# Expert sweep: PSUM chunking chosen per token group, with the accumulator additions interleaved into the Vector engine's loop body

A Trainium2 kernel in raw Bass, reviewed for correctness before it was run.

## The reference

~~~python
import math
import jax, jax.numpy as jnp
from jax import lax
import numpy as np
D_MODEL = 1024
BATCH = 1
SEQ = 1024
DEPTH = 1
DEC_BATCH = 8
DEC_SEQ = 1
PAST_LEN = 8192
PAGE_SIZE = 128
H_MLSTM = 4
DK_MLSTM = D_MODEL // 8
DV_MLSTM = D_MODEL // 8
W_MLSTM = H_MLSTM * DV_MLSTM
H_RET = 4
DK_RET = D_MODEL // 8
DV_RET = D_MODEL // 8
W_RET = H_RET * DV_RET
MIX_WIDTH = W_MLSTM + W_RET
CHUNK = 128
ROPE_BASE = 10000.0
EPS = 1e-6
PEER_HEADS = 8
PEER_NKEYS = 128
PEER_EXPERTS = PEER_NKEYS * PEER_NKEYS
PEER_QDIM = 256
PEER_HALF = PEER_QDIM // 2
PEER_TOPK = 16
PEER_BLOCK = 128
OFF_MQ = 0
OFF_MK = OFF_MQ + H_MLSTM * DK_MLSTM
OFF_MV = OFF_MK + H_MLSTM * DK_MLSTM
OFF_MO = OFF_MV + W_MLSTM
OFF_MI = OFF_MO + W_MLSTM
OFF_MF = OFF_MI + H_MLSTM
OFF_RQ = OFF_MF + H_MLSTM
OFF_RK = OFF_RQ + H_RET * DK_RET
OFF_RV = OFF_RK + H_RET * DK_RET
OFF_RG = OFF_RV + W_RET
PROJ_WIDTH = OFF_RG + W_RET
kernel_name = 'hymba_mlstm_retention_peer_step'
def rmsnorm(x, g):
    xf = x.astype(jnp.float32)
    y = xf * lax.rsqrt(jnp.mean(xf * xf, axis=-1, keepdims=True) + EPS)
    return (y * g.astype(jnp.float32)).astype(x.dtype)
def head_norm(h, g, n_heads):
    B, L, W = h.shape
    hh = h.reshape(B, L, n_heads, W // n_heads)
    mu = jnp.mean(hh, axis=-1, keepdims=True)
    var = jnp.mean(jnp.square(hh - mu), axis=-1, keepdims=True)
    hh = (hh - mu) * lax.rsqrt(var + EPS)
    return hh.reshape(B, L, W) * g.astype(jnp.float32)
def rotary(t, pos):
    d = t.shape[-1]
    half = d // 2
    inv = jnp.power(ROPE_BASE, -jnp.arange(half, dtype=jnp.float32) * (2.0 / d))
    ang = pos[:, None, :, None].astype(jnp.float32) * inv
    c, s = jnp.cos(ang), jnp.sin(ang)
    t1, t2 = t[..., :half], t[..., half:]
    return jnp.concatenate([t1 * c - t2 * s, t1 * s + t2 * c], axis=-1)
def to_chunks(t, c):
    B, H, L = t.shape[:3]
    return jnp.moveaxis(t.reshape(B, H, L // c, c, *t.shape[3:]), 2, 0)
def from_chunks(t):
    nC, B, H, c = t.shape[:4]
    return jnp.moveaxis(t, 0, 2).reshape(B, H, nC * c, *t.shape[4:])
def mlstm_chunkwise(q, k, v, ig, lf, C0, n0, m0, c):
    causal = jnp.tril(jnp.ones((c, c), dtype=bool))
    def step(carry, inp):
        C, n, m = carry
        qc, kc, vc, ic, fc = inp
        b = jnp.cumsum(fc, axis=-1)
        d_intra = jnp.where(causal, b[..., :, None] - b[..., None, :] + ic[..., None, :], -jnp.inf)
        d_inter = b + m[..., None]
        m_t = jnp.maximum(d_inter, jnp.max(d_intra, axis=-1))
        w_inter = jnp.exp(d_inter - m_t)
        s = jnp.einsum('bhtd,bhjd->bhtj', qc, kc) * jnp.exp(d_intra - m_t[..., None])
        num = w_inter[..., None] * jnp.einsum('bhtd,bhde->bhte', qc, C) + jnp.einsum('bhtj,bhje->bhte', s, vc)
        den = w_inter * jnp.einsum('bhtd,bhd->bht', qc, n) + jnp.sum(s, axis=-1)
        h = num / jnp.maximum(jnp.abs(den), jnp.exp(-m_t))[..., None]
        b_last = b[..., -1]
        m_new = m_t[..., -1]
        a = jnp.exp(b_last[..., None] - b + ic - m_new[..., None])
        decay = jnp.exp(b_last + m - m_new)
        ka = kc * a[..., None]
        C = decay[..., None, None] * C + jnp.einsum('bhjd,bhje->bhde', ka, vc)
        n = decay[..., None] * n + jnp.sum(ka, axis=2)
        return (C, n, m_new), h
    (C, n, m), h = lax.scan(step, (C0, n0, m0),
                            (to_chunks(q, c), to_chunks(k, c), to_chunks(v, c), to_chunks(ig, c), to_chunks(lf, c)))
    return from_chunks(h), C, n, m
def retention_chunkwise(q, k, v, S0, c):
    H = q.shape[1]
    lg = jnp.log1p(-jnp.power(2.0, -5.0 - jnp.arange(H, dtype=jnp.float32)))
    idx = jnp.arange(c, dtype=jnp.float32)
    diff = idx[:, None] - idx[None, :]
    dmat = jnp.where(diff >= 0, jnp.exp(jnp.maximum(diff, 0.0) * lg[:, None, None]), 0.0)
    q_dec = jnp.exp((idx + 1.0) * lg[:, None])[..., None]
    k_dec = jnp.exp((c - 1.0 - idx) * lg[:, None])[..., None]
    chunk_dec = jnp.exp(c * lg)[:, None, None]
    def step(S, inp):
        qc, kc, vc = inp
        inner = jnp.einsum('bhtj,bhje->bhte', jnp.einsum('bhtd,bhjd->bhtj', qc, kc) * dmat, vc)
        cross = jnp.einsum('bhtd,bhde->bhte', qc, S) * q_dec
        S = chunk_dec * S + jnp.einsum('bhjd,bhje->bhde', kc * k_dec, vc)
        return S, inner + cross
    S, o = lax.scan(step, S0, (to_chunks(q, c), to_chunks(k, c), to_chunks(v, c)))
    return from_chunks(o), S
def peer_ffn(x, w_query, sub_keys, u_tab, v_tab):
    T, D = x.shape
    q = (x @ w_query).reshape(T, PEER_HEADS, 2, PEER_HALF)
    s = jnp.einsum('thpd,hpkd->thpk', q, sub_keys).astype(jnp.float32)
    s1, i1 = lax.top_k(s[:, :, 0], PEER_TOPK)
    s2, i2 = lax.top_k(s[:, :, 1], PEER_TOPK)
    n_cand = PEER_TOPK * PEER_TOPK
    cand_s = (s1[..., :, None] + s2[..., None, :]).reshape(T, PEER_HEADS, n_cand)
    cand_i = (i1[..., :, None] * PEER_NKEYS + i2[..., None, :]).reshape(T, PEER_HEADS, n_cand)
    top_s, top_pos = lax.top_k(cand_s, PEER_TOPK)
    e_idx = jnp.take_along_axis(cand_i, top_pos, axis=-1)
    gate = jax.nn.softmax(top_s, axis=-1)
    blk = math.gcd(T, PEER_BLOCK)
    nb = T // blk
    def block(args):
        xb, eb, gb = args
        a = jax.nn.gelu(jnp.einsum('thkd,td->thk', u_tab[eb], xb).astype(jnp.float32), approximate=False)
        return jnp.einsum('thk,thkd->td', (gb * a).astype(v_tab.dtype), v_tab[eb])
    out = lax.map(block, (x.reshape(nb, blk, D),
                          e_idx.reshape(nb, blk, PEER_HEADS, PEER_TOPK),
                          gate.reshape(nb, blk, PEER_HEADS, PEER_TOPK)))
    return out.reshape(T, D).astype(x.dtype)
def decoder_layer(x, pos0, C0, n0, m0, S0, rms_mix_g, w_in, b_ig, b_fg, norm_m_g, norm_r_g,
                  w_out, rms_ffn_g, w_query, sub_keys, peer_u, peer_v):
    B, L, D = x.shape
    f32 = jnp.float32
    xn = rmsnorm(x, rms_mix_g)
    p = (xn @ w_in).astype(f32)
    def heads(lo, nh, d):
        return p[..., lo:lo + nh * d].reshape(B, L, nh, d).transpose(0, 2, 1, 3)
    mq = heads(OFF_MQ, H_MLSTM, DK_MLSTM)
    mk = heads(OFF_MK, H_MLSTM, DK_MLSTM) * (DK_MLSTM ** -0.5)
    mv = heads(OFF_MV, H_MLSTM, DV_MLSTM)
    mo = jax.nn.sigmoid(p[..., OFF_MO:OFF_MO + W_MLSTM])
    ig = (p[..., OFF_MI:OFF_MI + H_MLSTM] + b_ig.astype(f32)).transpose(0, 2, 1)
    lf = jax.nn.log_sigmoid(p[..., OFF_MF:OFF_MF + H_MLSTM] + b_fg.astype(f32)).transpose(0, 2, 1)
    pos = pos0[:, None] + jnp.arange(L, dtype=jnp.int32)[None, :]
    rq = rotary(heads(OFF_RQ, H_RET, DK_RET), pos)
    rk = rotary(heads(OFF_RK, H_RET, DK_RET), pos) * (DK_RET ** -0.5)
    rv = heads(OFF_RV, H_RET, DV_RET)
    rg = p[..., OFF_RG:OFF_RG + W_RET]
    c = math.gcd(L, CHUNK)
    hm, C, n, m = mlstm_chunkwise(mq, mk, mv, ig, lf, C0.astype(f32), n0.astype(f32), m0.astype(f32), c)
    hr, S = retention_chunkwise(rq, rk, rv, S0.astype(f32), c)
    hm = hm.transpose(0, 2, 1, 3).reshape(B, L, W_MLSTM)
    hr = hr.transpose(0, 2, 1, 3).reshape(B, L, W_RET)
    mix = jnp.concatenate([mo * head_norm(hm, norm_m_g, H_MLSTM),
                           jax.nn.silu(rg) * head_norm(hr, norm_r_g, H_RET)], axis=-1)
    x = x + (mix.astype(x.dtype) @ w_out)
    hn = rmsnorm(x, rms_ffn_g)
    x = x + peer_ffn(hn.reshape(B * L, D), w_query, sub_keys, peer_u, peer_v).reshape(B, L, D)
    return x, C.astype(C0.dtype), n.astype(n0.dtype), m.astype(m0.dtype), S.astype(S0.dtype)
def setup_inputs(seed: int = 0) -> dict:
    key = jax.random.key(seed)
    ks = jax.random.split(key, 20)
    nrm = jax.random.normal
    f32 = jnp.float32
    return {
        'x_prompt': nrm(ks[0], (BATCH, SEQ, D_MODEL), f32),
        'x_sample': nrm(ks[1], (DEC_BATCH, DEC_SEQ, D_MODEL), f32),
        'state_mlstm_C': 0.1 * nrm(ks[2], (DEPTH, DEC_BATCH, H_MLSTM, DK_MLSTM, DV_MLSTM), f32),
        'state_mlstm_n': 0.1 * nrm(ks[3], (DEPTH, DEC_BATCH, H_MLSTM, DK_MLSTM), f32),
        'state_mlstm_m': nrm(ks[4], (DEPTH, DEC_BATCH, H_MLSTM), f32),
        'state_ret_S': nrm(ks[5], (DEPTH, DEC_BATCH, H_RET, DK_RET, DV_RET), f32),
        'pos_sample': jnp.full((DEC_BATCH,), PAST_LEN, dtype=jnp.int32),
        'rms_mix_g': 1.0 + 0.02 * nrm(ks[6], (DEPTH, D_MODEL), f32),
        'w_in': nrm(ks[7], (DEPTH, D_MODEL, PROJ_WIDTH), f32) * D_MODEL ** -0.5,
        'b_igate': 0.1 * nrm(ks[8], (DEPTH, H_MLSTM), f32),
        'b_fgate': jnp.linspace(3.0, 6.0, H_MLSTM, dtype=f32)[None, :] + 0.01 * nrm(ks[9], (DEPTH, H_MLSTM), f32),
        'norm_mlstm_g': 1.0 + 0.02 * nrm(ks[10], (DEPTH, W_MLSTM), f32),
        'norm_ret_g': 1.0 + 0.02 * nrm(ks[11], (DEPTH, W_RET), f32),
        'w_out': nrm(ks[12], (DEPTH, MIX_WIDTH, D_MODEL), f32) * MIX_WIDTH ** -0.5,
        'rms_ffn_g': 1.0 + 0.02 * nrm(ks[13], (DEPTH, D_MODEL), f32),
        'w_query': nrm(ks[14], (DEPTH, D_MODEL, PEER_HEADS * PEER_QDIM), f32) * D_MODEL ** -0.5,
        'sub_keys': nrm(ks[15], (DEPTH, PEER_HEADS, 2, PEER_NKEYS, PEER_HALF), f32) * PEER_HALF ** -0.5,
        'peer_u': nrm(ks[16], (DEPTH, PEER_EXPERTS, D_MODEL), f32) * D_MODEL ** -0.5,
        'peer_v': nrm(ks[17], (DEPTH, PEER_EXPERTS, D_MODEL), f32) * PEER_HEADS ** -0.5,
        'rms_final_g': 1.0 + 0.02 * nrm(ks[18], (D_MODEL,), f32),
    }
def reference(x_prompt, x_sample, state_mlstm_C, state_mlstm_n, state_mlstm_m, state_ret_S, pos_sample,
              rms_mix_g, w_in, b_igate, b_fgate, norm_mlstm_g, norm_ret_g, w_out, rms_ffn_g,
              w_query, sub_keys, peer_u, peer_v, rms_final_g):
    hp, hs = x_prompt, x_sample
    Bp = x_prompt.shape[0]
    sd = state_mlstm_C.dtype
    pos_prompt = jnp.zeros((Bp,), jnp.int32)
    pC, pn, pm, pS, sC, sn, sm, sS = [], [], [], [], [], [], [], []
    for l in range(DEPTH):
        w = (rms_mix_g[l], w_in[l], b_igate[l], b_fgate[l], norm_mlstm_g[l], norm_ret_g[l], w_out[l],
             rms_ffn_g[l], w_query[l], sub_keys[l], peer_u[l], peer_v[l])
        zC = jnp.zeros((Bp, H_MLSTM, DK_MLSTM, DV_MLSTM), sd)
        zn = jnp.zeros((Bp, H_MLSTM, DK_MLSTM), sd)
        zm = jnp.zeros((Bp, H_MLSTM), sd)
        zS = jnp.zeros((Bp, H_RET, DK_RET, DV_RET), state_ret_S.dtype)
        hp, C, n, m, S = decoder_layer(hp, pos_prompt, zC, zn, zm, zS, *w)
        pC.append(C); pn.append(n); pm.append(m); pS.append(S)
        hs, C, n, m, S = decoder_layer(hs, pos_sample, state_mlstm_C[l], state_mlstm_n[l], state_mlstm_m[l],
                                       state_ret_S[l], *w)
        sC.append(C); sn.append(n); sm.append(m); sS.append(S)
    y_prompt = rmsnorm(hp, rms_final_g)
    y_sample = rmsnorm(hs, rms_final_g)
    return (y_prompt, y_sample, jnp.stack(pC), jnp.stack(pn), jnp.stack(pm), jnp.stack(pS),
            jnp.stack(sC), jnp.stack(sn), jnp.stack(sm), jnp.stack(sS))
_drawn_inputs = setup_inputs
def setup_inputs(seed=0):
    import zlib
    import numpy as np
    out = dict(_drawn_inputs(seed))
    spreads = {}
    factors = {'norm_mlstm_g': 37.76, 'norm_ret_g': 35.83, 'rms_final_g': 23.774, 'rms_ffn_g': 16.07}
    for name, (base, spread) in spreads.items():
        noise = np.random.default_rng([zlib.crc32(name.encode()), seed]).standard_normal(out[name].shape)
        drawn = base * np.exp(spread * noise) if base else spread * noise
        out[name] = __import__('jax').numpy.asarray(drawn.astype(out[name].dtype))
    for name, factor in factors.items():
        out[name] = (out[name] * factor).astype(out[name].dtype)
    return out
~~~

## The kernel before

This version passed the check below.

Parts that the change does not touch are left out, as marked.

~~~python
from contextlib import ExitStack
import numpy as np
import concourse.bass as bass
from concourse import mybir
F32 = mybir.dt.float32
F32R = mybir.dt.float32r
U32 = mybir.dt.uint32
I32 = mybir.dt.int32
ALU = mybir.AluOpType
ACT = mybir.ActivationFunctionType
AX = mybir.AxisListType
P = 128
D = 1024
ND = D // P
SEQ = 1024
NC = SEQ // P
NS = 8
T = SEQ + NS
NT = NC + 1
H = 4
EPS = 1e-6
SCALE = float(P) ** -0.5
PH, NK, TOPK = 8, 128, 16
GROUPS = [range(0, 4), range(4, NC), range(NC, NT)]
SUB = 64
NSUB = SEQ // SUB
LOW = -3.0e38
PROJ = 520
Q0, K0, V0, ONE0, O0 = 0, P, 2 * P, 3 * P, 3 * P + 1
NEG = -1.0e30
# ... lines 31 to 57 left out
UNITS = [(dk, g) for g in range(2) for dk in range(ND)] + [(0, 2)]
# ... lines 59 to 85 left out
def build(nc, A, O):
    with ExitStack() as top:
        def sb(ctx, name, shape, dt=F32):
            return ctx.enter_context(nc.sbuf_tensor(name, shape, dt))
        def ps(ctx, name, shape=(P, 512), dt=F32):
            return ctx.enter_context(nc.psum_tensor(name, list(shape), dt))
        held = {}
        def sem(name):
            if name not in held:
                held[name] = top.enter_context(nc.semaphore(name))
# ... lines 96 to 103 left out
        x2_dram = nc.dram_tensor("x2_scratch", (T, D), F32, kind="Internal").ap()
        g_dram = nc.dram_tensor("gate_scratch", (NSUB, NK, NK, SUB), F32, kind="Internal").ap()
# ... lines 106 to 109 left out
        with ExitStack() as mixer:
            mixer_stages(nc, A, O, mixer, sb, ps, sem, clear, ident, hnT, x2_dram, x2_saved)
        with ExitStack() as routing:
            routing_stages(nc, A, routing, sb, ps, sem, ident, hnT, g_dram, g_tail)
        for group in range(2):
            if group:
                clear("x_")
            with ExitStack() as sweep:
                expert_sweep(nc, A, O, sweep, sb, ps, sem, ident, hnT, g_dram, g_tail, x2_dram, group)
def mixer_stages(nc, A, O, own, sb, ps, sem, clear, ident, hnT, x2_dram, x2_saved):
    mix = sb(own, "mix", [P, NT, D])
# ... lines 121 to 126 left out
    with ExitStack() as st, nc.Block() as block:
# ... lines 128 to 130 left out
        xn = sb(st, "xn", [P, NT, D])
        bank = [ps(st, f"n_tr{i}") for i in range(4)]
        x_in = [sem(f"x_in{t}") for t in range(NT)]
        const_in, ones_set, sq_done, ms_done, root_done, rstd_done, xn_done, tr_done, tr_free = (
# ... lines 135 to 171 left out
    with ExitStack() as st, nc.Block() as block:
# ... lines 173 to 184 left out
        M = sb(st, "M", [H, T])
# ... lines 186 to 188 left out
        decmd = sb(st, "decmd", [H, H, 2 * NC])
        pi = [ps(st, f"g_i{i}") for i in range(3)]
        pf = [ps(st, f"g_f{i}") for i in range(3)]
        pc, pd = ps(st, "g_cols"), ps(st, "g_dec")
        gate_in, pre_done, z_done, e1_done, e2_done, rows_done, cols_ps, cols_out, dec_ps, exp_out, m_out, chain = (
            sem(n) for n in ("gate_in", "gate_pre", "gate_z", "gate_exp", "gate_ln", "gate_rows", "cols_ps",
                             "cols_out", "dec_ps", "cols_exp", "m_out", "gate_chain"))
        TC = T // 3
# ... lines 197 to 278 left out
    consts = own.enter_context(ExitStack())
    head_loop(nc, A, O, sb, ps, sem, ident, xnT, mix, cols, dec, negmd, False)
    clear("h_")
    head_loop(nc, A, O, sb, ps, sem, ident, xnT, mix, cols, dec, negmd, True)
    with ExitStack() as st, nc.Block() as block:
        mixT = sb(st, "mixT", [P, ND, T])
# ... lines 285 to 288 left out
        rstd = sb(st, "rstd2", [P, NT])
        bank = [ps(st, f"o_tr{i}") for i in range(4)]
        py = [ps(st, f"o_y{i}") for i in range(4)]
        x_in = sem("x2_in")
        wo_in, ones_set, mt_done, mt_free, y_done, x2_done, sq_done, ms_done, root_done, rstd_done, hn_done, h_done, h_free = (
# ... lines 294 to 351 left out
def head_loop(nc, A, O, sb, ps, sem, ident, xnT, mix, cols, dec, negmd, ret):
    n0 = "r" if ret else "m"
    base = H if ret else 0
    W = P if ret else P + 1
    with ExitStack() as st, nc.Block() as block:
        w = sb(st, n0 + "_w", [P, 2, ND, 512])
        pr = sb(st, n0 + "_pr", [P, NT, PROJ])
        gate = sb(st, n0 + "_gate", [P, NT, P])
        dm = sb(st, n0 + "_dm", [P, H if ret else 1, SEQ if not ret else P])
        hh = sb(st, n0 + "_h", [P, NT, P])
        hx = sb(st, n0 + "_hx", [P, P + 1])
# ... lines 363 to 368 left out
        C = sb(st, n0 + "_C", [P, H, W])
# ... lines 370 to 385 left out
        else:
            neg = sb(st, "m_neg", [P, P])
            ones4 = sb(st, "m_ones4", [H, P])
            pb = ps(st, "m_pb", (P, 1024))
        pp = [ps(st, f"{n0}_pp{i}") for i in range(2)]
        pt, pS, pA, pU = (ps(st, f"{n0}_p{i}") for i in "tSAU")
        names = ("w_in0 w_in1 const_in preset bc_done arg_done dm_done pj_done pj_out tr_done "
                 "tr_out rot_done s_done sd_done ka_done a_done h_done u_done c_done kb_done "
                 "up_done cs_done hs_done heads_done root_done out_c out_cs chain cs_in var_done").split()
        S = {n: sem("h_" + n) for n in names}
        TOK = [t for t in range(NT)]
# ... lines 397 to 420 left out
        def _(pe):
            mm, tp = nc.tensor.matmul, nc.tensor.transpose
            pe.wait_ge(S["const_in"], 16 * (7 if ret else 3))
            with pe.Fori(0, H) as h:
                hb = h % 2
                def project(t, part):
                    if part == 0:
                        if t == 0:
                            pe.wait_ge(S["w_in0"], ((h + 2) // 2) * 16)
                            pe.wait_ge(S["w_in1"], ((h + 1) // 2) * 16)
                            pe.wait_ge(S["pj_out"], h * NT)
                    for k in range(4 * part, 4 * part + 4):
                        last = mm(pp[t % 2][:rows(t), :], xnT[:, k, t * P:t * P + rows(t)], w[:, hb, k, :],
                                  start=(k == 0), stop=(k == ND - 1))
                    if part == 1:
                        last.then_inc(S["pj_done"], 1)
                if not ret:
                    pe.wait_ge(S["arg_done"], h * NC)
                    for i in range(2):
                        last = mm(pb[:, i * 512:(i + 1) * 512], ones4[:, :], negmd[:, h, i * 512:(i + 1) * 512],
                                  start=True, stop=True)
                    last.then_inc(S["bc_done"], 1)
                project(0, 0)
                project(0, 1)
                for t in TOK:
# ... lines 446 to 455 left out
                    if t < NC:
                        pe.wait_ge(S["sd_done"], h * NC + t)
                        mm(pS[:, 0:P], qkT[:, t % 2, P:2 * P], qkT[:, t % 2, 0:P], start=True,
                           stop=True).then_inc(S["s_done"], 1)
                        pe.wait_ge(S["ka_done"], h * NC + t + 1)
                        pe.wait_ge(S["c_done"], h * NC + t)
                        mm(pU[:, 0:W], ka[:, :], pr[:, t, V0:V0 + W], start=True, stop=True).then_inc(S["u_done"], 1)
                    if t + 1 < NT:
                        project(t + 1, 1)
                    if t < NC:
                        pe.wait_ge(S["sd_done"], h * NC + t + 1)
                        pe.wait_ge(S["h_done"], h * NT + t)
                        last = mm(pA[:, 0:W], sd[:, :], pr[:, t, V0:V0 + W], start=True, stop=True)
                        if t:
                            last = mm(pA[:, 256:256 + W], qkT[:, t % 2, 0:P], C[:, h, :], start=True, stop=True)
                        last.then_inc(S["a_done"], 1)
                for n in range(NS):
# ... lines 473 to 475 left out
                    if n == 0:
                        pe.wait_ge(S["c_done"], h * NC + NC)
                    mm(pU[:, 0:W], kbig[:, n, :], pr[:NS, NC, V0:V0 + W], start=True,
                       stop=True).then_inc(S["up_done"], 1)
                pe.wait_ge(S["cs_done"], h * NS + NS)
                pe.wait_ge(S["h_done"], h * NT + NC)
                for n in range(NS):
                    last = mm(pA[:, 0:W], qm[:, n, :], cs[:, h, n, :], start=(n == 0), stop=(n == NS - 1))
                last.then_inc(S["hs_done"], 1)
        @block.scalar
        def _(act):
# ... lines 487 to 492 left out
            with act.Fori(0, H) as h:
                act.wait_ge(S["heads_done"], h)
                for t in TOK:
# ... lines 496 to 500 left out
                    ac(pr[:r, t, 0:3 * P], pp[t % 2][:r, 0:3 * P], ACT.Copy).then_inc(S["pj_out"], 1)
                    if t == 0 and not ret:
                        act.wait_ge(S["arg_done"], h * NC + NC)
                        ac(dm[:, 0, :], dm[:, 0, :], ACT.Exp).then_inc(S["dm_done"], 1)
# ... lines 505 to 518 left out
        def _(dve):
# ... lines 520 to 529 left out
            if ret:
                TP = [6.28125, 253 / 131072, 2 * np.pi - 6.28125 - 253 / 131072]
# ... lines 532 to 545 left out
            with dve.Fori(0, H) as h:
                ch.enter(h, PER["ret" if ret else "mlstm"])
                g0 = h + base
                if not ret:
                    dve.wait_ge(S["bc_done"], h + 1)
                    dve.wait_ge(S["sd_done"], h * NC)
# ... lines 552 to 555 left out
                for t in TOK:
# ... lines 557 to 578 left out
                    if t < NC:
                        dve.wait_ge(S["u_done"], h * NC + t)
                        v.tensor_scalar(ka[:, :], kk, acol, SCALE, ALU.mult, ALU.mult).then_inc(S["ka_done"], 1)
                        dve.wait_ge(S["s_done"], h * NC + t + 1)
                        if not ret and t == 0:
                            dve.wait_ge(S["dm_done"], h + 1)
                        dve.wait_ge(S["a_done"], h * NC + t)
# ... lines 586 to 600 left out
                    else:
# ... lines 602 to 612 left out
                        ch.link(v.tensor_copy(hx[:r, 0:W], pA[:r, 0:W]))
                    if not ret:
                        ch.link(v.tensor_scalar(den[:r, 0:1], hx[:r, P:P + 1], -1.0, cols[:r, t, 2, bass.ds(h, 1)],
                                                ALU.mult, ALU.max))
# ... lines 617 to 641 left out
PER = {"mlstm": 73, "ret": 74, "select": 315, "decode": 13}
def routing_stages(nc, A, own, sb, ps, sem, ident, hnT, g_dram, g_tail):
# ... lines 644 to 646 left out
    with ExitStack() as both:
# ... lines 648 to 650 left out
        with ExitStack() as st, nc.Block() as block:
# ... lines 652 to 661 left out
            spare, carrier, zero1 = (sb(st, "spare" + x, [P, 1]) for x in "abc")
            pq = [ps(st, f"s_q{i}") for i in range(3)]
            pscore = [ps(st, f"s_s{i}", (P, 4, 2, NK)) for i in range(2)]
            wq_in = [sem(f"wq_in{i}") for i in range(2)]
            sk_in, q_done, q_out, score_done, score_used, zeroed, pair_done, chain = (
                sem(n) for n in ("sk_in", "q_done", "q_out", "score_done", "score_used", "s_zeroed", "pair_done", "s_chain"))
            TC = T // 3
# ... lines 669 to 678 left out
            def _(pe):
                pe.wait_ge(sk_in, 16)
                with pe.Fori(0, 4) as pr:
                    for s in range(2):
# ... lines 683 to 693 left out
                        for gi, g in enumerate(GROUPS):
# ... lines 695 to 697 left out
                            for q, t in enumerate(g):
                                for side in range(2):
                                    if gi == 1 and q == len(g) - 1 and side == 1:
                                        pe.wait_ge(score_used, pr * 6 + u)
                                    last = nc.tensor.matmul(pscore[u % 2][:rows(t), q, side, :],
# ... lines 703 to 706 left out
            def _(act):
                with act.Fori(0, 4) as pr:
                    for s in range(2):
                        for side in range(2):
                            for c in range(3):
                                n = 6 * s + 3 * side + c
                                act.wait_ge(q_done, 12 * pr + n + 1)
                                if side == 0 and c == 0:
                                    act.wait_ge(score_done, pr * 6)
                                nc.scalar.activation(qT[:, s, side, c * TC:(c + 1) * TC], pq[c][:, 0:TC],
                                                     ACT.Copy).then_inc(q_out, 1)
            @block.vector
            def _(dve):
# ... lines 720 to 729 left out
                with dve.Fori(0, 4) as pr:
# ... lines 731 to 775 left out
                    F = NT * 2 * TOPK
# ... lines 777 to 783 left out
        with ExitStack() as st, nc.Block() as block:
# ... lines 785 to 793 left out
            e = sb(st, "d_e", [P, 3, K8])
            pt = [ps(st, f"d_t{i}") for i in range(2)]
            cst, diff_done, exp_done, e_done, t_done, t_out, chain = (
                sem(n) for n in ("d_const", "d_diff", "d_exp", "d_edone", "d_tdone", "d_tout", "d_chain"))
# ... lines 798 to 829 left out
                    ch.mark(v.tensor_copy(i1[:r, :, :, :].rearrange("p (a s) i k -> p a (s i k)", s=2),
                                          idx[:r, :, t, :, :, :].rearrange("p a s i k -> p a (s i k)")))
                    ch.link(v.tensor_copy(pu[:r, :].rearrange("p (a x) -> p a x", a=4),
                                          posn[:r, :, t, :, :].rearrange("p a s k -> p a (s k)")))
                    dve.wait_ge(t_done, t)
                    for a in range(4):
                        last = v.tensor_tensor(se[:r, 2 * a:2 * a + 2, :], tops[:r, a, t, :, :],
                                               tops[:r, a, t, :, 0:1].broadcast_to([r, 2, TOPK]), ALU.subtract)
                    last.then_inc(diff_done, 1)
                    ch.mark(v.tensor_scalar(ab_u[:r, 0, :], pu[:r, :], 4, None, ALU.logical_shift_right))
                    ch.link(v.tensor_scalar(ab_u[:r, 1, :], pu[:r, :], TOPK - 1, None, ALU.bitwise_and))
                    ch.link(v.tensor_copy(ab[:r, :, :], ab_u[:r, :, :]))
                    for side in range(2):
                        ch.link(v.tensor_tensor(oh[:r, :, :], ab[:r, side, :].unsqueeze(2).broadcast_to([r, K8, TOPK]),
                                                zero16[:r, :].unsqueeze(1).broadcast_to([r, K8, TOPK]), ALU.is_equal))
                        oh4 = oh[:r, :, :].rearrange("p (h k) j -> p h k j", k=TOPK)
                        ch.link(v.tensor_tensor(oh4, oh4, i1[:r, :, side, :].unsqueeze(2).broadcast_to(
                            [r, PH, TOPK, TOPK]), ALU.mult))
                        ch.link(v.tensor_reduce(e[:r, side, :], oh[:r, :, :], AX.X, ALU.add))
                    dve.wait_ge(exp_done, t + 1)
                    ch.link(v.tensor_reduce(sm[:r, :, 0], se[:r, :, :], AX.X, ALU.add))
                    ch.link(v.reciprocal(sm[:r, :, 1], sm[:r, :, 0]))
                    v.tensor_tensor(e[:r, 2, :].rearrange("p (h k) -> p h k", k=TOPK), se[:r, :, :],
                                    sm[:r, :, 1:2].broadcast_to([r, PH, TOPK]), ALU.mult).then_inc(e_done, 1)
                    dve.wait_ge(e_done, t + 1)
                with dve.Fori(0, NC) as t:
                    ch.enter(t, PER["decode"])
                    body(t, P)
                    ch.leave(NC)
                body(NC, NS)
    with ExitStack() as st, nc.Block() as block:
        STEP, HALF = 8, 4
        iota = sb(st, "iota", [P, NK])
        one1 = sb(st, "one1", [P, STEP, NK])
        one2 = sb(st, "one2", [P, STEP, NK])
        gbuf = sb(st, "gbuf", [P, 2, NK, SUB])
        pg = [ps(st, f"g_p{i}") for i in range(2)]
        cst, slot_free, hot_done, bank_full, bank_out = (
            sem(n) for n in ("g_const", "g_slot_free", "g_hot", "g_full", "g_bank_out"))
        saved = [sem(f"g_saved{i}") for i in range(2)]
        @block.sync
        def _(sp):
            sp.dma_start(iota[:, :], A["iota"]).then_inc(cst, 16)
            with sp.Fori(0, NSUB // 2) as j:
                for s in range(2):
                    sp.wait_ge(bank_out, 32 * j + 16 * s + 16)
                    sp.dma_start(g_dram[2 * j + s], gbuf[:, s, :, :]).then_inc(saved[s], 16)
            for s in range(2):
                sp.wait_ge(saved[s], 16 * (NSUB // 2))
        @block.vector
        def _(dve):
            v = nc.vector
            dve.wait_ge(cst, 16)
            def step(i):
                for k in range(STEP):
                    tok = bass.ds(i * STEP + k, 1)
                    dve.wait_ge(slot_free, i * STEP + k + 1)
                    v.tensor_scalar(one1[:, k, :], iota[:, :], e1T[:, tok], None, ALU.is_equal)
                    v.tensor_scalar(one2[:, k, :], iota[:, :], e2T[:, tok], gtT[:, tok], ALU.is_equal,
                                    ALU.mult).then_inc(hot_done, 1)
            with dve.Fori(0, SEQ // STEP) as i:
                step(i)
            step(SEQ // STEP)
        @block.tensor
        def _(pe):
            pe.sem_inc(slot_free, STEP)
            def step(i):
                for k in range(STEP):
                    if k % HALF == 0:
                        pe.wait_ge(bank_out, 2 * i)
                    pe.wait_ge(hot_done, i * STEP + k + 1)
                    last = nc.tensor.matmul(pg[k // HALF][:, (k % HALF) * NK:(k % HALF + 1) * NK], one2[:, k, :],
                                            one1[:, k, :], start=True, stop=True)
                    last.then_inc(slot_free, 1)
            with pe.Fori(0, SEQ // STEP) as i:
                step(i)
            step(SEQ // STEP)
        @block.scalar
        def _(act):
            def out(i, b, dst):
                act.wait_ge(slot_free, STEP * i + STEP + HALF * (b + 1))
                nc.scalar.activation(dst, pg[b][:, :].rearrange("p (t i) -> p i t", t=HALF),
                                     ACT.Copy).then_inc(bank_out, 1)
            with act.Fori(0, NSUB // 2) as j:
                for s in range(2):
                    act.wait_ge(saved[s], 16 * j)
                    with act.Fori(0, SUB // STEP) as i:
                        for b in range(2):
                            out((2 * j + s) * (SUB // STEP) + i, b, gbuf[:, s, :, bass.ds(i * STEP + b * HALF, HALF)])
            for b in range(2):
                out(SEQ // STEP, b, g_tail[:, :, b * HALF:(b + 1) * HALF])
def expert_sweep(nc, A, O, own, sb, ps, sem, ident, hnT, g_dram, g_tail, x2_dram, group):
    n0 = f"x{group}_"
    t0 = group * 512
    TG = 512 if group == 0 else T - 512
    C = TG // 2
    SG = 512 // SUB
    NP = NK // 2
    acc = sb(own, n0 + "acc", [P, ND, TG])
    with ExitStack() as st, nc.Block() as block:
        hn_hi, hn_lo = (sb(st, n0 + "hn" + x, [P, ND, TG], F32R) for x in ("h", "l"))
        u_raw = sb(st, n0 + "uraw", [P, 2, 2, ND, P])
        v_raw = sb(st, n0 + "vraw", [P, 2, 2, D])
        g_raw = sb(st, n0 + "graw", [P, 2, SG, 2, SUB])
        u_hi, u_lo = (sb(st, n0 + "u" + x, [P, 2, ND, P], F32R) for x in ("h", "l"))
        v_hi, v_lo = (sb(st, n0 + "v" + x, [P, 2, 2, D], F32R) for x in ("h", "l"))
        w_hi, w_lo = (sb(st, n0 + "w" + x, [P, 2, 2, TG], F32R) for x in ("h", "l"))
        gel = sb(st, n0 + "gel", [P, 2, TG])
        wf = sb(st, n0 + "wf", [P, 2, TG])
        pa = [ps(st, f"{n0}pa{i}", (P, 2, 512)) for i in range(2)]
        pv = [ps(st, f"{n0}pv{i}", (P, 2, 512)) for i in range(2)]
        u_in, v_in, g_in = ([sem(f"x_{x}_in{i}") for i in range(2)] for x in "uvg")
        hn_hi_done, hn_lo_done, uhi_done, ulo_done, vhi_done, vlo_done, a_done, gelu_done, wf_done, whi_done, \
            wlo_done, vmm_done, acc_done = (
                sem("x_" + n) for n in ("hnhi", "hnlo", "uhi", "ulo", "vhi", "vlo", "adone", "gelu", "wf", "whi",
                                      "wlo", "vmm", "accd"))
        def steps(eng, body):
            body(0, 0, True, False)
            with eng.Fori(0, NP // 2 - 1) as j:
                body(2 * j + 1, 1, False, False)
                body(2 * j + 2, 0, False, False)
            body(NP - 1, 1, False, True)
        @block.sync
        def _(sp):
            def load(g, s):
                sp.dma_start(u_raw[:, s], A["peer_u"][g]).then_inc(u_in[s], 16)
                sp.dma_start(g_raw[:, s].rearrange("p c e t -> p c (e t)"),
                             g_dram[group * SG:(group + 1) * SG, :, bass.ds(2 * g, 2), :].rearrange(
                                 "c i e t -> i c (e t)")).then_inc(g_in[s], 16)
                sp.dma_start(v_raw[:, s], A["peer_v"][g]).then_inc(v_in[s], 16)
            for s in range(2):
                load(s, s)
            with sp.Fori(0, NP // 2 - 1) as j:
                for s in range(2):
                    g = 2 * j + s
                    sp.wait_ge(ulo_done, 2 * g + 2)
                    sp.wait_ge(wf_done, 2 * g + 2)
                    sp.wait_ge(vlo_done, 2 * g + 2)
                    load(g + 2, s)
        @block.tensor
        def _(pe):
            mm = nc.tensor.matmul
            def up(g, e):
                n = 2 * g + e
                pe.wait_ge(ulo_done, n + 1)
                for c in range(2):
                    s = slice(c * C, (c + 1) * C)
                    for k in range(ND):
                        mm(pa[e][:, c, 0:C], u_hi[:, e, k, :], hn_hi[:, k, s], start=(k == 0), stop=False)
                        mm(pa[e][:, c, 0:C], u_hi[:, e, k, :], hn_lo[:, k, s], start=False, stop=False)
                        last = mm(pa[e][:, c, 0:C], u_lo[:, e, k, :], hn_hi[:, k, s], start=False,
                                  stop=(k == ND - 1))
                last.then_inc(a_done, 1)
            def down(g, s):
                pe.wait_ge(wlo_done, 2 * g + 2)
                pe.wait_ge(vlo_done, 2 * g + 2)
                for b in range(ND):
                    pe.wait_ge(acc_done, 8 * g + b)
                    d = slice(b * P, (b + 1) * P)
                    for c in range(2):
                        t = slice(c * C, (c + 1) * C)
                        for e in range(2):
                            mm(pv[b % 2][:, c, 0:C], v_hi[:, s, e, d], w_hi[:, s, e, t], start=(e == 0), stop=False)
                            mm(pv[b % 2][:, c, 0:C], v_hi[:, s, e, d], w_lo[:, s, e, t], start=False, stop=False)
                            last = mm(pv[b % 2][:, c, 0:C], v_lo[:, s, e, d], w_hi[:, s, e, t], start=False,
                                      stop=(e == 1))
                    last.then_inc(vmm_done, 1)
            def body(g, s, first, last):
                for e in range(2):
                    if not first:
                        pe.wait_ge(gelu_done, 2 * g + e - 1)
                    up(g, e)
                if not first:
                    down(g - 1, 1 - s)
            pe.wait_ge(hn_lo_done, ND)
            steps(pe, body)
            down(NP - 1, 1)
        @block.scalar
        def _(act):
            def cp(dst, src):
                return nc.scalar.activation(dst, src, ACT.Copy)
            for k in range(ND):
                cp(hn_hi[:, k, :], hnT[:, k, t0:t0 + TG]).then_inc(hn_hi_done, 1)
            for e in range(2):
                act.wait_ge(u_in[0], 16)
                cp(u_hi[:, e], u_raw[:, 0, e]).then_inc(uhi_done, 1)
            def body(g, s, first, last):
                passes = loads_of(g, s)
                for e in range(2):
                    n = 2 * g + e
                    act.wait_ge(a_done, n + 1)
                    if not first:
                        act.wait_ge(wf_done, n - 1)
                    nc.scalar.activation(gel[:, e, :].rearrange("p (c t) -> p c t", c=2), pa[e][:, :, 0:C],
                                         ACT.Gelu).then_inc(gelu_done, 1)
                    if not last:
                        act.wait_ge(u_in[1 - s], 16 * loads_of(g + 1, 1 - s))
                        cp(u_hi[:, e], u_raw[:, 1 - s, e]).then_inc(uhi_done, 1)
                    if e == 0 and not first:
                        act.wait_ge(vmm_done, ND * (g - 1))
                    act.wait_ge(v_in[s], 16 * passes)
                    cp(v_hi[:, s, e, :], v_raw[:, s, e, :]).then_inc(vhi_done, 1)
                    act.wait_ge(wf_done, n + 1)
                    cp(w_hi[:, s, e, :], wf[:, e, :]).then_inc(whi_done, 1)
            steps(act, body)
        @block.vector
        def _(dve):
            v = nc.vector
            def lo(dst, src, hi):
                return v.tensor_tensor(dst, src, hi.bitcast(F32), ALU.subtract)
            v.memset(acc[:, :, :], 0.0).then_inc(acc_done, 1)
            for k in range(ND):
                dve.wait_ge(hn_hi_done, k + 1)
                lo(hn_lo[:, k, :], hnT[:, k, t0:t0 + TG], hn_hi[:, k, :]).then_inc(hn_lo_done, 1)
            for e in range(2):
                dve.wait_ge(uhi_done, e + 1)
                lo(u_lo[:, e], u_raw[:, 0, e], u_hi[:, e]).then_inc(ulo_done, 1)
            def add(g):
                dve.wait_ge(acc_done, ND * g + 1)
                for b in range(ND):
                    dve.wait_ge(vmm_done, ND * g + b + 1)
                    a3 = acc[:, b, :].rearrange("p (c t) -> p c t", c=2)
                    v.tensor_tensor(a3, a3, pv[b % 2][:, :, 0:C], ALU.add).then_inc(acc_done, 1)
            def body(g, s, first, last):
                passes = loads_of(g, s)
                for e in range(2):
                    n = 2 * g + e
                    if not last:
                        dve.wait_ge(uhi_done, n + 3)
                        lo(u_lo[:, e], u_raw[:, 1 - s, e], u_hi[:, e]).then_inc(ulo_done, 1)
                    dve.wait_ge(gelu_done, n + 1)
                    dve.wait_ge(g_in[s], 16 * passes)
                    if not first:
                        dve.wait_ge(whi_done, n - 1)
                        dve.wait_ge(wlo_done, n - 1)
                    mul = v.tensor_tensor(wf[:, e, 0:512].rearrange("p (c t) -> p c t", c=SG),
                                          gel[:, e, 0:512].rearrange("p (c t) -> p c t", c=SG), g_raw[:, s, :, e, :],
                                          ALU.mult)
                    if group:
                        mul = v.tensor_tensor(wf[:, e, 512:TG], gel[:, e, 512:TG], g_tail[:, n, :], ALU.mult)
                    mul.then_inc(wf_done, 1)
                    dve.wait_ge(vhi_done, n + 1)
                    lo(v_lo[:, s, e, :], v_raw[:, s, e, :], v_hi[:, s, e, :]).then_inc(vlo_done, 1)
                    dve.wait_ge(whi_done, n + 1)
                    lo(w_lo[:, s, e, :], wf[:, e, :], w_hi[:, s, e, :]).then_inc(wlo_done, 1)
                if not first:
                    add(g - 1)
            steps(dve, body)
            add(NP - 1)
    TL = range(4) if group == 0 else range(4, NT)
    with ExitStack() as st, nc.Block() as block:
        x2 = sb(st, n0 + "x2", [P, NT, D])
        gf = sb(st, n0 + "gf", [P, D])
        junk = sb(st, n0 + "junk", [P, D])
        ss = sb(st, n0 + "ss", [P, NT])
        rstd = sb(st, n0 + "rstd", [P, NT])
        pt = [ps(st, f"{n0}pt{i}") for i in range(4)]
        x_in = sem("x_e_xin")
        g_in2, ones_set, tr_done, x_done, sq_done, ms_done, root_done, rstd_done, xs_done, y_done, y_out = (
            sem("x_e_" + n) for n in ("g", "ones", "tr", "x", "sq", "ms", "root", "rstd", "xs", "y", "out"))
        @block.sync
        def _(sp):
            sp.dma_start(gf[:, :], A["g_final"]).then_inc(g_in2, 16)
            for t in TL:
                sp.dma_start(x2[:rows(t), t, :], x2_dram[t * P:t * P + rows(t), :]).then_inc(x_in, 16)
            for i, t in enumerate(TL):
                sp.wait_ge(y_done, i + 1)
                sp.dma_start(O["y"][t * P:t * P + rows(t), :], x2[:rows(t), t, :]).then_inc(y_out, 16)
            sp.wait_ge(y_out, 16 * len(TL))
        @block.tensor
        def _(pe):
            for i, t in enumerate(TL):
                for n in range(2):
                    u = 2 * i + n
                    if u >= 4:
                        pe.wait_ge(x_done, u - 3)
                    for k in range(4):
                        last = nc.tensor.transpose(pt[u % 4][:rows(t), k * P:(k + 1) * P],
                                                   acc[:, 4 * n + k, t * P - t0:t * P - t0 + rows(t)], ident[:, :])
                    last.then_inc(tr_done, 1)
        @block.scalar
        def _(act):
            act.wait_ge(ones_set, 1)
            for i, t in enumerate(TL):
                act.wait_ge(x_done, 2 * i + 2)
                if i:
                    act.wait_ge(sq_done, i)
                nc.scalar.activation(junk[:rows(t), :], x2[:rows(t), t, :], ACT.Square,
                                     accum_out=ss[:rows(t), t:t + 1]).then_inc(sq_done, 1)
            act.wait_ge(ms_done, 1)
            nc.scalar.activation(rstd[:, :], ss[:, :], ACT.Sqrt).then_inc(root_done, 1)
        @block.vector
        def _(dve):
            nc.vector.memset(ss[:, :], 1.0).then_inc(ones_set, 1)
            dve.wait_ge(x_in, 16 * len(TL))
            for i, t in enumerate(TL):
                for n in range(2):
                    u = 2 * i + n
                    s = slice(n * 512, (n + 1) * 512)
                    dve.wait_ge(tr_done, u + 1)
                    nc.vector.tensor_tensor(x2[:rows(t), t, s], pt[u % 4][:rows(t), :], x2[:rows(t), t, s],
                                            ALU.add).then_inc(x_done, 1)
            dve.wait_ge(sq_done, len(TL))
            nc.vector.tensor_scalar(ss[:, :], ss[:, :], 1.0 / D, EPS, ALU.mult, ALU.add).then_inc(ms_done, 1)
            dve.wait_ge(root_done, 1)
            nc.vector.reciprocal(rstd[:, :], rstd[:, :]).then_inc(rstd_done, 1)
            dve.wait_ge(rstd_done, 1)
            dve.wait_ge(g_in2, 16)
            for i, t in enumerate(TL):
                nc.vector.scalar_tensor_tensor(x2[:rows(t), t, :], x2[:rows(t), t, :], rstd[:rows(t), t:t + 1],
                                               gf[:rows(t), :], ALU.mult, ALU.mult).then_inc(y_done, 1)
def loads_of(g, s):
    return g // 2 + 1
def constants():
    f = np.float32
    j, t = np.arange(P)[:, None], np.arange(P)[None, :]
    lg = np.log1p(-np.power(2.0, -5.0 - np.arange(H)))
    dmat = np.stack([np.where(j <= t, np.exp(np.maximum(t - j, 0) * g), 0.0) for g in lg], axis=1)
    idx = np.arange(P)[:, None]
    rcol = np.stack([np.exp((idx + 1) * lg), np.exp((P - 1 - idx) * lg), np.exp(P * lg) + 0 * idx], axis=1)
    inv = np.power(f(10000.0), -np.arange(P // 2, dtype=f) * f(2.0 / P)).astype(f)
    ang = (np.arange(SEQ, dtype=f)[:, None] * inv).astype(f).astype(np.float64)
    cosin = np.stack([np.cos(ang), np.sin(ang)]).reshape(2, NC, P, P // 2).transpose(2, 0, 1, 3)
    start = np.ones((H, T))
    start[:, 0:SEQ:P] = 0
    start[:, SEQ:] = 0
    c = {
        "ident": np.eye(P),
        "iota": np.broadcast_to(np.arange(P), (P, P)),
        "start_mask": start,
        "delta4": np.eye(H),
        "ones4": np.ones((H, P)),
        "neg": np.where(j <= t, 0.0, NEG),
        "dmask": np.broadcast_to((np.eye(NS) * SCALE)[:, :, None], (NS, NS, P)),
        "dmat": dmat,
        "cosin": cosin,
        "rcol": rcol,
        "rdec1": np.broadcast_to(np.exp(lg), (P, H)),
        "inv": np.broadcast_to(inv, (NS, P // 2)),
    }
    return {k: np.ascontiguousarray(v, dtype=f) for k, v in c.items()}
def lay_out(x_prompt, x_sample, state_mlstm_C, state_mlstm_n, state_mlstm_m, state_ret_S, pos_sample,
            rms_mix_g, w_in, b_igate, b_fgate, norm_mlstm_g, norm_ret_g, w_out, rms_ffn_g,
            w_query, sub_keys, peer_u, peer_v, rms_final_g):
# ... lines 1174 to 1176 left out
    HP = H * P
# ... lines 1178 to 1200 left out
OUTPUTS = {"y": (T, D), "cm": (H, P, P + 1), "csm": (H, P, NS, P + 1), "m": (H, 1 + NS), "cr": (H, P, P), "csr": (H, P, NS, P)}
def kernel(**inputs):
    import concourse.bacc as bacc
    from concourse.bass_utils import run_bass_kernel_spmd
    nc = bacc.Bacc("TRN2", target_bir_lowering=False, num_devices=1)
    arrays = {**lay_out(**{k: np.asarray(v) for k, v in inputs.items()}), **constants()}
    arrays = {f"in_{k}": np.ascontiguousarray(v) for k, v in arrays.items()}
    A = {k[3:]: nc.dram_tensor(k, v.shape, mybir.dt.from_np(v.dtype), kind="ExternalInput").ap()
         for k, v in arrays.items()}
    O = {k: nc.dram_tensor(f"out_{k}", s, F32, kind="ExternalOutput").ap() for k, s in OUTPUTS.items()}
# ... lines 1211 to 1218 left out
~~~

## The change

The sweep over the experts handles 512 tokens in the first group and 520 in the second. The change sizes each PSUM tile to the group, so that 512 tokens fill one bank in a single chunk, and spends the freed banks on a deeper ring of output tiles (`NV` of 4 instead of 2). The Vector engine's additions into `acc` move from the end of the body into four pairs placed between the second half's other work. TensorE can then fill the next output block while VectorE still drains earlier ones.

~~~diff
--- before.py
+++ after.py
@@ -921,9 +921,11 @@
 def expert_sweep(nc, A, O, own, sb, ps, sem, ident, hnT, g_dram, g_tail, x2_dram, group):
     n0 = f"x{group}_"
     t0 = group * 512
     TG = 512 if group == 0 else T - 512
-    C = TG // 2
+    CH = -(-TG // 512)
+    C = TG // CH
+    NV = 4 // CH
     SG = 512 // SUB
     NP = NK // 2
     acc = sb(own, n0 + "acc", [P, ND, TG])
     with ExitStack() as st, nc.Block() as block:
@@ -935,10 +937,10 @@
         v_hi, v_lo = (sb(st, n0 + "v" + x, [P, 2, 2, D], F32R) for x in ("h", "l"))
         w_hi, w_lo = (sb(st, n0 + "w" + x, [P, 2, 2, TG], F32R) for x in ("h", "l"))
         gel = sb(st, n0 + "gel", [P, 2, TG])
         wf = sb(st, n0 + "wf", [P, 2, TG])
-        pa = [ps(st, f"{n0}pa{i}", (P, 2, 512)) for i in range(2)]
-        pv = [ps(st, f"{n0}pv{i}", (P, 2, 512)) for i in range(2)]
+        pa = [ps(st, f"{n0}pa{i}", (P, CH, 512)) for i in range(2)]
+        pv = [ps(st, f"{n0}pv{i}", (P, CH, 512)) for i in range(NV)]
         u_in, v_in, g_in = ([sem(f"x_{x}_in{i}") for i in range(2)] for x in "uvg")
         hn_hi_done, hn_lo_done, uhi_done, ulo_done, vhi_done, vlo_done, a_done, gelu_done, wf_done, whi_done, \
             wlo_done, vmm_done, acc_done = (
                 sem("x_" + n) for n in ("hnhi", "hnlo", "uhi", "ulo", "vhi", "vlo", "adone", "gelu", "wf", "whi",
@@ -971,9 +973,9 @@
             mm = nc.tensor.matmul
             def up(g, e):
                 n = 2 * g + e
                 pe.wait_ge(ulo_done, n + 1)
-                for c in range(2):
+                for c in range(CH):
                     s = slice(c * C, (c + 1) * C)
                     for k in range(ND):
                         mm(pa[e][:, c, 0:C], u_hi[:, e, k, :], hn_hi[:, k, s], start=(k == 0), stop=False)
                         mm(pa[e][:, c, 0:C], u_hi[:, e, k, :], hn_lo[:, k, s], start=False, stop=False)
@@ -983,16 +985,16 @@
             def down(g, s):
                 pe.wait_ge(wlo_done, 2 * g + 2)
                 pe.wait_ge(vlo_done, 2 * g + 2)
                 for b in range(ND):
-                    pe.wait_ge(acc_done, 8 * g + b)
+                    pe.wait_ge(acc_done, ND * g + b + 1)
                     d = slice(b * P, (b + 1) * P)
-                    for c in range(2):
+                    for c in range(CH):
                         t = slice(c * C, (c + 1) * C)
                         for e in range(2):
-                            mm(pv[b % 2][:, c, 0:C], v_hi[:, s, e, d], w_hi[:, s, e, t], start=(e == 0), stop=False)
-                            mm(pv[b % 2][:, c, 0:C], v_hi[:, s, e, d], w_lo[:, s, e, t], start=False, stop=False)
-                            last = mm(pv[b % 2][:, c, 0:C], v_lo[:, s, e, d], w_hi[:, s, e, t], start=False,
+                            mm(pv[b % NV][:, c, 0:C], v_hi[:, s, e, d], w_hi[:, s, e, t], start=(e == 0), stop=False)
+                            mm(pv[b % NV][:, c, 0:C], v_hi[:, s, e, d], w_lo[:, s, e, t], start=False, stop=False)
+                            last = mm(pv[b % NV][:, c, 0:C], v_lo[:, s, e, d], w_hi[:, s, e, t], start=False,
                                       stop=(e == 1))
                     last.then_inc(vmm_done, 1)
             def body(g, s, first, last):
                 for e in range(2):
@@ -1019,9 +1021,9 @@
                     n = 2 * g + e
                     act.wait_ge(a_done, n + 1)
                     if not first:
                         act.wait_ge(wf_done, n - 1)
-                    nc.scalar.activation(gel[:, e, :].rearrange("p (c t) -> p c t", c=2), pa[e][:, :, 0:C],
+                    nc.scalar.activation(gel[:, e, :].rearrange("p (c t) -> p c t", c=CH), pa[e][:, :, 0:C],
                                          ACT.Gelu).then_inc(gelu_done, 1)
                     if not last:
                         act.wait_ge(u_in[1 - s], 16 * loads_of(g + 1, 1 - s))
                         cp(u_hi[:, e], u_raw[:, 1 - s, e]).then_inc(uhi_done, 1)
@@ -1036,28 +1038,34 @@
         def _(dve):
             v = nc.vector
             def lo(dst, src, hi):
                 return v.tensor_tensor(dst, src, hi.bitcast(F32), ALU.subtract)
-            v.memset(acc[:, :, :], 0.0).then_inc(acc_done, 1)
+            v.memset(acc[:, :, :], 0.0).then_inc(acc_done, NV)
             for k in range(ND):
                 dve.wait_ge(hn_hi_done, k + 1)
                 lo(hn_lo[:, k, :], hnT[:, k, t0:t0 + TG], hn_hi[:, k, :]).then_inc(hn_lo_done, 1)
             for e in range(2):
                 dve.wait_ge(uhi_done, e + 1)
                 lo(u_lo[:, e], u_raw[:, 0, e], u_hi[:, e]).then_inc(ulo_done, 1)
-            def add(g):
-                dve.wait_ge(acc_done, ND * g + 1)
-                for b in range(ND):
+            def add(g, blocks):
+                for b in blocks:
+                    if b == 0:
+                        dve.wait_ge(acc_done, NV + ND * g)
                     dve.wait_ge(vmm_done, ND * g + b + 1)
-                    a3 = acc[:, b, :].rearrange("p (c t) -> p c t", c=2)
-                    v.tensor_tensor(a3, a3, pv[b % 2][:, :, 0:C], ALU.add).then_inc(acc_done, 1)
+                    a3 = acc[:, b, :].rearrange("p (c t) -> p c t", c=CH)
+                    v.tensor_tensor(a3, a3, pv[b % NV][:, :, 0:C], ALU.add).then_inc(acc_done, 1)
             def body(g, s, first, last):
                 passes = loads_of(g, s)
+                def sums(e, part):
+                    if e == 1 and not first:
+                        add(g - 1, (2 * part, 2 * part + 1))
                 for e in range(2):
                     n = 2 * g + e
+                    sums(e, 0)
                     if not last:
                         dve.wait_ge(uhi_done, n + 3)
                         lo(u_lo[:, e], u_raw[:, 1 - s, e], u_hi[:, e]).then_inc(ulo_done, 1)
+                    sums(e, 1)
                     dve.wait_ge(gelu_done, n + 1)
                     dve.wait_ge(g_in[s], 16 * passes)
                     if not first:
                         dve.wait_ge(whi_done, n - 1)
@@ -1067,16 +1075,16 @@
                                           ALU.mult)
                     if group:
                         mul = v.tensor_tensor(wf[:, e, 512:TG], gel[:, e, 512:TG], g_tail[:, n, :], ALU.mult)
                     mul.then_inc(wf_done, 1)
+                    sums(e, 2)
                     dve.wait_ge(vhi_done, n + 1)
                     lo(v_lo[:, s, e, :], v_raw[:, s, e, :], v_hi[:, s, e, :]).then_inc(vlo_done, 1)
+                    sums(e, 3)
                     dve.wait_ge(whi_done, n + 1)
                     lo(w_lo[:, s, e, :], wf[:, e, :], w_hi[:, s, e, :]).then_inc(wlo_done, 1)
-                if not first:
-                    add(g - 1)
             steps(dve, body)
-            add(NP - 1)
+            add(NP - 1, range(ND))
     TL = range(4) if group == 0 else range(4, NT)
     with ExitStack() as st, nc.Block() as block:
         x2 = sb(st, n0 + "x2", [P, NT, D])
         gf = sb(st, n0 + "gf", [P, D])
~~~

## The check

The check is the build for the chip, then a run in the instruction-level simulator with its race detector on. The run must end, and the outputs must be finite and agree with the reference within bounds. The ways it can end:

A. it passes
B. a data race: two accesses to the same memory (SBUF, PSUM or DRAM) that nothing orders, a PSUM bank conflict among them
C. a semaphore race: a wait that different increments can meet, or an increment or clear that is not ordered with a wait and can change what the wait sees
D. deadlock or hang: instructions wait on each other for ever, whether the build finds the cycle, the simulator stops, or the run times out
E. NaN or inf turns up in an output or on the way
F. wrong values: finite, but they differ from the reference by more than the check allows
G. a read of memory that was never written or still holds another tile's data, or an access out of bounds
H. the build refuses the kernel: no space, an operand or instruction that the hardware rules do not allow, or a check of the builder such as low-precision accumulation
I. the chip stops the program with an error

## The review, before the run

**Shapes and banks.** Group 0 has TG=512, so CH=1, C=512, NV=4. Group 1 has TG=520, so CH=2, C=260, NV=2.
- PSUM use is 2·1+4·1=6 banks in group 0 and 2·2+2·2=8 in group 1. The old code used 8 in both.
- Each matmul writes at most 512 fp32 into one bank, which is the limit in the Trainium skill's PSUM page.
- The views `"p (c t) -> p c t", c=CH` match `pa[e][:, :, 0:C]` and `pv[b % NV][:, :, 0:C]` in both groups.
- SBUF sizes do not change.

**`pv` ring, the place most changed.** Number the output blocks m = 8g+b.
- NV divides ND=8, so `b % NV` equals m mod NV across passes.
- TensorE waits `acc_done >= ND * g + b + 1` = m+1. The counter holds NV (from the memset) plus the finished additions.
- The wait therefore needs m+1−NV additions, so block m−NV has been drained. That is m−4 in group 0 and m−2 in group 1, exactly the previous user of the bank.
- The first NV blocks pass on the memset alone.
- In the other direction, VectorE waits `vmm_done >= ND * g + b + 1` before reading.
- All increments of `acc_done` come from VectorE in order, and all of `vmm_done` from TensorE, so no wait can be met by a stray increment. `clear("x_")` runs before group 1.

**`acc` read-modify-write.** `dve.wait_ge(acc_done, NV + ND * g)` at b=0 demands the memset and every addition of earlier passes. Later pairs of the same pass touch other blocks of `acc`. The four `sums` calls cover 0..7 once, and the last pass is added by `add(NP - 1, range(ND))`.

**Deadlock.** VectorE now blocks at the start of e=1 on `down(g-1)` blocks 0 and 1.
- TensorE reaches them after `up(g,1)`, which needs `ulo_done >= 2g+2` and `gelu_done >= 2g`. Both are produced during body g−1.
- `down(g-1)` needs `wlo_done` and `vlo_done >= 2g`, also from body g−1.
- With NV=2, block 2 needs addition 0 and block 3 needs addition 1. Both are issued before VectorE waits on `uhi_done` 2g+4.
- ScalarE reaches that copy after `a_done` 2g+2 and `wf_done` 2g. Neither depends on the additions still to come.
- `gelu_done` 2g+2 and `vhi_done` 2g+2 follow without waiting for blocks 4..7. `whi_done` 2g+2 needs only `wf_done` 2g+2, which VectorE has already issued.
- In the last body the `u_lo` part is skipped, but `sums` still runs. No cycle exists.

**Reuse of `v_lo`, `w_lo`, `w_hi`, `v_hi`.** Body g writes slot s, last read by `down(g-2)`.
- VectorE has waited for all eight `vmm_done` of that pass by `sums(1, 3)` of body g−1, before body g begins.
- ScalarE keeps its own `vmm_done >= ND * (g - 1)`.
- The `w_lo` write after `sums(e, 3)` goes to the other slot from the one `down(g-1)` reads.

**Unchanged orders.** `u_lo` is rewritten only after `uhi_done`, which follows `a_done`. `wf` is guarded by `whi_done` and `wlo_done` at n−1. The raw loads wait on `ulo_done`, `wf_done` and `vlo_done`. `pa[e]` waits on `gelu_done`.

**Numerics.** Each output element gets the same products in the same order. `start` opens and `stop` closes one group per bank.

**Least trust.** `v.memset(...).then_inc(acc_done, NV)` raises a compute semaphore by 4 or 2 in one instruction. Every compute increment visible elsewhere is by 1, although `pe.sem_inc(slot_free, STEP)` already adds 8 and feeds waits on the values between. `NV + ND * g` also puts the integer on the left of a loop expression, which the shown code did not do before. Either could only fail at the build, and neither looks forbidden.

Chances: A 90%, B 2%, C 1%, D 2%, E 0.5%, F 1%, G 0.5%, H 2.5%, I 0.5%.

Forecast: A

## The result

The version passed the check.

## Which parts matter

Each of these was run through the same check:

- the change without its part at lines 987 to 994 (from `pe.wait_ge(acc_done, 8 * g + b)`) of the kernel before: was refused by the build ("IndexError: index 1 for dimension 1 is out of range [0, 1) for [128, 1, 512]. Note bass does not support negative indexing. /   line 1007, in _: steps(pe, body) /   line 951, in steps: body(2 * j + 1, 1, False, False)")
- the change without its part at lines 1023 to 1040 (from `nc.scalar.activation(gel[:, e, :].rearrange("p (c t) -> p c t", c=2), `) of the kernel before: deadlocked ("DeadlockException: Deadlock detected! / simulate(): machine quiescent with 18 timeline(s) still parked — deadlock: /   core 0 I-4830: parked on SemWait { wait: SyncWait { sync_type: semaphore, id: 213, ant_name: Some("x_wf"), wait_mode: sem_ge_reg, wait_value: None, wait_reg: Some("SP_tmp_4826") }, receive_overhead_ns: 0 }")

## Why

The riskiest place is the credit count on `acc_done`, which now guards a `pv` ring of two depths. Number the output blocks m = 8g+b. The memset gives NV and each addition gives 1, so `pe.wait_ge(acc_done, ND * g + b + 1)` lets block m start only after m+1−NV additions. That covers block m−NV, the previous user of `pv[b % NV]`. NV is 4 in group 0 and 2 in group 1. Both divide ND=8, so the ring does not shift between passes.

VectorE reads a bank only after `dve.wait_ge(vmm_done, ND * g + b + 1)`. Its wait `NV + ND * g` at b=0 asks for the memset plus all additions of earlier passes. No other engine increments `acc_done`.

The run without the part at lines 1023 to 1040 tests this credit. That part holds the Gelu view and the memset's increment, so the memset gives 1 again. In group 0, VectorE's order is:
- the memset, leaving `acc_done` at 1;
- body 0;
- body 1 with e=0;
- `sums(1, 0)` in body 1 with e=1, which waits for `acc_done` 4.

The only later increments are the additions behind that wait, on the same engine, so VectorE holds itself. TensorE passes block 0 of `down(0)`, which needs 1, and stops at block 1, which needs 2.

In the sync loop at j=0, s=1, g is 1. The wait for `ulo_done` 4 passes, because the count is 5. The next wait wants `wf_done` 4. VectorE has given 3, and the fourth stands behind its parked wait. This agrees with the reported wait on `x_wf` with a register named `SP_tmp_4826`. The tool text lists no other waits, so the rest is counted from the code.

The run without the part at lines 987 to 994 tests the shapes. The old `for c in range(2)` indexes chunk 1 of a `pv` tile whose middle dimension is CH=1 in group 0, and the build refuses index 1 for `[128, 1, 512]`. Tile shape, `range(CH)` and C therefore have to change together.

The same part holds the TensorE wait, which that run never reached. With a credit of NV, the old `8 * g + b` would allow block m after only m−NV additions. Block m−NV would then not be known to be drained when its bank is rewritten (not run).

Moving the additions into e=1 adds no cycle. At `sums(1, 0)` of body g, VectorE needs `down(g-1)`. TensorE reaches it after `up(g, 1)`, which wants `ulo_done` 2g+2 and `gelu_done` 2g, both from body g−1. `down(g-1)` wants `wlo_done` and `vlo_done` 2g, also from body g−1. With NV=2, each pair of blocks needs only the pair before it added, and the four `sums` calls run in that order.

Numbers hold because each output element still gets the same products in the same order, with one accumulation group open per bank. A 512-column chunk just fills one bank.

The evidence leaves some points open. The second run reverted the Gelu view as well, and whether `c=2` alone would matter in group 0 is not run. The new wait, the `b == 0` wait and the placement of each `sums` call were not removed singly.

## On a chip

The Trainium skill's main page says compute semaphores increment by 1, while the memset adds NV (4 or 2) in one instruction. The simulator accepted it, and nothing shown says what the chip does with it.

## The review in hindsight

The forecast was right. The deciding step was the count on the `pv` ring: "The wait therefore needs m+1−NV additions, so block m−NV has been drained", together with "The first NV blocks pass on the memset alone." The run with the memset's increment put back to 1 (and the Gelu view reverted) deadlocked at the consumer's side of the count: VectorE's wait `NV + ND * g`, which the review read as demanding the memset and every earlier addition, then asks for more than the memset gives. TensorE's wait alone would have left a shallower ring (not run).

The place named for least trust, `v.memset(...).then_inc(acc_done, NV)`, was indeed the line on which all waits on `acc_done` rest. The doubt was aimed at whether the build would accept it, and the pass answers that for the build and the simulator.

One statement was loose. The review said an integer on the left of a loop expression was new, but `8 * g + b` and `ND * g + 1` already multiply from the left. Only adding from the left is new among the lines printed.

## What to carry to other kernels

When a ring's depth changes, recount three numbers together: the credit given at the start, the producer's wait, and any consumer wait that includes the credit. Here, giving 1 where the waits expected NV parked VectorE on a wait that only its own later instructions could meet. When a tile's chunk count becomes a variable, every loop and index over the old constant has to follow; a leftover `range(2)` stopped the build.
